# A change to a kernel

A Trainium2 kernel in raw Bass. Each change is traced through the code before it is run; then its result is given, and at the end why.

## The inputs

From the reference program:

~~~python
D_MODEL = 1024
BATCH = 1
SEQ = 512
DEPTH = 1
HEAD_DIM = 128
MIX_WIDTH = D_MODEL
GDN_WIDTH = MIX_WIDTH // 2
RET_WIDTH = MIX_WIDTH - GDN_WIDTH
GDN_HEADS = GDN_WIDTH // HEAD_DIM
RET_HEADS = RET_WIDTH // HEAD_DIM
SHORT_CONV = 4
FFN_CONV = 3
D_FF = ((8 * D_MODEL // 3 + 255) // 256) * 256
CHUNK = 64
RET_ROPE_BASE = 10000.0
EPS = 1e-6
IN_SPLITS = (GDN_WIDTH, GDN_WIDTH, GDN_WIDTH, GDN_WIDTH, GDN_HEADS, GDN_HEADS,
             RET_WIDTH, RET_WIDTH, RET_WIDTH, RET_WIDTH)
IN_COLS = 4 * GDN_WIDTH + 2 * GDN_HEADS + 4 * RET_WIDTH
DEPTH_2 = 2
HEAD_DIM_2 = 64
Q_HEADS = 8
KV_HEADS = 2
GROUP = Q_HEADS // KV_HEADS
ATTN_WIDTH = Q_HEADS * HEAD_DIM_2
KV_WIDTH = KV_HEADS * HEAD_DIM_2
WINDOW = 128
BLOCK = 128
POOL_WIDTH = D_MODEL - ATTN_WIDTH
POOL_WINDOWS = (2, 4, 8, 16)
POOL_GROUPS = len(POOL_WINDOWS)
POOL_GC = POOL_WIDTH // POOL_GROUPS
EVEN_IN = ATTN_WIDTH + 2 * KV_WIDTH + ATTN_WIDTH + POOL_WIDTH + POOL_WIDTH
CONV_WIDTH = D_MODEL
CONV_K = 31
def setup_inputs(seed=0):
    out = dict(first_inputs(seed))
    for name, value in second_inputs(seed + 1).items():
        if name != "x":
            out[name + "_2"] = value
    return out
def setup_inputs(seed=0):
    import zlib
    import numpy as np
    out = dict(_drawn_inputs(seed))
    spreads = {}
    factors = {'gdn_norm_w': 4.504, 'mlp_norm_w': 2.939, 'a_sinks_2': 3.802, 'c_ln_b_2': 4.766}
    for name, (base, spread) in spreads.items():
        noise = np.random.default_rng([zlib.crc32(name.encode()), seed]).standard_normal(out[name].shape)
        drawn = base * np.exp(spread * noise) if base else spread * noise
        out[name] = __import__('jax').numpy.asarray(drawn.astype(out[name].dtype))
    for name, factor in factors.items():
        out[name] = (out[name] * factor).astype(out[name].dtype)
    return out
~~~

## The kernel

This version passes the check below. Parts that the changes do not touch are left out, as marked.

~~~python
import math
from contextlib import ExitStack
import numpy as np
import concourse.bass as bass
from concourse import mybir
P = 128
S = 512
D = 1024
KT = D // P
NB = S // P
H = 4
GW = H * P
# ... lines 13 to 31 left out
MUL, ADD, SUB = ALU.mult, ALU.add, ALU.subtract
# ... lines 33 to 48 left out
              (1, 0, 0, 4), (1, 0, 4, 4), (1, 1, 0, 4), (1, 1, 4, 2), (1, 1, 6, 2),
              (2, 0, 0, 2), (2, 0, 2, 2), (2, 0, 4, 2), (2, 1, 0, 2), (2, 1, 2, 2), (2, 1, 4, 2))
FILL = {1: 0, 2: 1, 3: 2, 5: 3, 6: 4, 7: 5, 8: 6}
TAP_PHASES = 4
TAP_STEPS = 8
HEAD = TAP_PHASES * (TAP_STEPS - 1)
GPW = S + HEAD
CONV_AFTER = {2 * k + 4: k for k in range(KT)}
SHIFT_AFTER = 8
SQUARES_AT = {11: (0, 1), 13: (2, 3), 15: (4,), 17: (5,), 19: (6, 7)}
SUMS_AFTER = 20
REST_BANK = [4, 5, 4, 5, 6, 7, 4, 5]
RET_GAP = [21, 22, 23, 24]
DECAYED_AT = [20, 21, 23, 25]
ROTATED_AT = {16: (16,), 17: (17,), 18: (18,), 19: (19,), 21: (20,), 22: (21, 22), 23: (21, 23)}
BK = 8
LEVEL_AT = {21: 2, 22: 3, 23: 4, 24: 5}
FIRST_LEVEL = min(LEVEL_AT.values())
SILU_AT = {3: [0], 4: [1], 5: [2], 6: [3], 7: [4], 8: [5], 9: [6], 10: [7], 11: [8, 9], 12: [10, 11]}
T_AT = min(LEVEL_AT)
QUADS = (U1, U2, U6, U7)
WIDE = (12, U8, U8 + 4)
def unit_half(n):
    for q in QUADS:
        if 0 <= n - 2 * q < 8:
            return q + (n - 2 * q) % 4, (n - 2 * q) // 4
    return n // 2, n % 2
def halves_when_done(u):
    for q in QUADS:
        if 0 <= u - q < 4:
            return 2 * q + 5 + u - q
    for q in WIDE:
        if 0 <= u - q < 4:
            return 2 * q + 8
    return 2 * u + 2
def wide(u):
    return any(0 <= u - q < 4 for q in WIDE)
def split_when_free(p):
    if p == U5 // 2:
        return 2 * U5 - 7
    return 4 * p - 2 if 2 * (p - 2) in QUADS else 4 * (p - 1)
def m7(n):
    return M7 + n + (1 if n > SHIFT_AFTER else 0)
def squares_before(st):
    return 8 * (st if st < 3 else st - 1)
def group(p):
    return p if 2 * p < U5 else p - U5 // 2 + U4 // 2 + DOWN_GROUPS
def slot(p):
    return group(p) % 2
def loads_of_group(r):
    n = 0
    for q in range(r % 2, r + 1, 2):
        n += 0 if q < 2 else 1 if q == 2 else 3 if group(U6 // 2) <= q < group(U7 // 2) else 2
    return n
def loads_before(p):
    return loads_of_group(group(p))
def down_half(n):
    if not 2 * U4 <= n < 2 * U5:
        return None
    j, r = divmod(n - 2 * U4, DOWN_HALVES)
    if j == 0:
        return 0, FIRST_PAIR[r][0], r
    return j, min(r // 4, 2), r % 4 if r < 8 else r - 8
def build(nc, a, const, out):
    ctx = ExitStack()
    with ctx:
        base = (nc.sbuf_base + 31) // 32 * 32
        def at(name, shape, dt, off):
            return nc.alloc_sbuf_tensor_at(name, shape, dt, offset=base + off)
        def sem(name):
            return ctx.enter_context(nc.semaphore(name))
        RAW = at("raw", [P, 2, KT, 256], F32, 0)
        WH = at("w_hi", [P, 4, 4, P], F32R, 16384)
        WL = at("w_lo", [P, 4, 4, P], F32R, 24576)
        XA = at("x_a", [P, KT, 2, S], F32R, 32768)
        AR = 65536
# ... lines 125 to 130 stand in the diff
        VEC = PAR[:, 0:NVEC]
        GCW = PAR[:, 88:136].rearrange("p (i t) -> p i t", i=4)
        MCW = PAR[:, 136:268].rearrange("p (i t) -> p i t", i=3)
        DCW = PAR[:, 272:520].rearrange("p (i t) -> p i t", i=CK)
        RCOL = at("rstd_col", [P, NB], F32, G + 7200)
        CB = at("const_bias", [P, 4], F32, G + 7232)
        KQ = at("kq", [P, H, 2, S], F32, AR)
        V = at("v", [P, H, S], F32, AR + 16384)
        RV = at("ret_v", [P, H, NB, P], F32, AR + 24576)
        XT = at("x_t", [P, KT, S], F32, AR + 16384)
# ... lines 141 to 146 stand in the diff
        DIAG = at("k_gram_diagonal", [P, NB * H, P], F32, AR + 65536)
        QSQ = at("q_sq_and_o_sq", [P, H, S], F32, AR + 112640)
        EB = at("eb", [P, NB * H, P], F32, AR + 65536)
        XZ = at("xz", [P, NB, H, P], F32, AR + 73728)
        LB = at("lb", [P, NB * H, P], F32, AR + 73728)
        RR = at("rr", [P, H, S], F32, AR + 73728)
        VB = at("vb", [P, H, P], F32, AR + 81920)
        KD = at("kd", [P, H, P], F32, AR + 86016)
        UU = at("uu", [P, H, P], F32, AR + 90112)
        QD = at("qd", [P, H, P], F32, AR + 92160)
        ST8 = at("state", [P, H, P], F32, AR + 94208)
        CS = at("cos_sin", [P, 2, S], F32, AR + 96256)
        DR = at("ret_decay", [P, H, S], F32, AR + 100352)
        RQ = at("rq", [P, 2, S], F32, AR + 108544)
        RK = at("rk", [P, 2, S], F32, AR + 112640)
        RS = at("ret_s", [P, NB, P], F32, AR + 116736)
        RKT = at("ret_k_by_token", [P, 3, P], F32, AR + 118784)
        RST = at("ret_state", [P, 3, P], F32, AR + 120320)
        RQX = at("ret_q_decayed", [P, 2, 3, P], F32, AR + 121856)
        SC = at("scratch", [P, 4, S], F32, AR + 124960)
        MASK = at("masks", [P, 3 * P + 6 * 64], F32, AR + 133152)
        AB = at("ab", [16, S], F32, AR + 136224)
        ABR = at("ab_raw", [P, KT, 8], F32, AR + 138272)
        SM = at("small", [P, 12, 16], F32, G + 7264)
        ABW = at("ab_hi_lo", [P, KT, 16], F32R, AR + 116736)
        ABT = SM[:, 0:2, :].rearrange("p a b -> p (a b)").rearrange("p (c e) -> p c e", e=8)
        UPPER = MASK[:, 0:P]
        LOWER = MASK[:, P:2 * P]
        BLOCK = MASK[:, 2 * P:3 * P]
        EYEB = MASK[:, 3 * P:3 * P + BK]
        BLOCK32 = MASK[:, 3 * P + BK:3 * P + BK + 32]
        DQ = at("blocks_cut", [P, NB * H, 32], F32, AR + 73728)
        DH = at("blocks_half", [P, NB * H, 16], F32, AR + 73728 + 2048)
        DB = at("blocks", [P, NB * H, BK], F32, AR + 73728 + 3072)
        XD = at("blocks_inv", [P, NB * H, BK], F32, AR + 73728 + 4096)
# ... lines 182 to 187 stand in the diff
        KBETA = SM[:, 9, :]
        KSSQ = SM[:, 10, :]
        GC = SM[:, 4, :]
        EGC = SM[:, 5, :]
        BEN = SM[:, 6, :]
        KDC = SM[:, 7, :]
        SPR = SM[:, 8, :]
        SPM = SM[:, 9, :]
        SPB = SM[:, 10, :]
        ALD = SM[:, 11, 0:8]
        RES = at("res", [P, KT, S], F32, AR)
        XB = at("x_b", [P, KT, 2, S], F32R, AR + 16384)
        ACTS = at("mlp_act", [P, FT, 2, S], F32R, AR + 49152)
        XT2 = at("x_t2", [P, KT, S], F32, AR + 96256)
        SQ2 = at("sq2", [P, 2, S], F32, AR + 69632)
        XS2 = at("x_sums2", [P, 4, 2, 256], F32R, 32768 + 24576)
        XS3 = at("x_sums3", [P, 4, 2, 256], F32R, AR + 28672)
        XS4 = at("x_sums4", [P, 4, 2, 256], F32R, AR + 36864)
        XSUM = (ACTS[:, 0:4, :, 256:512], XS2[:, :, :, :], XS3[:, :, :, :], XS4[:, :, :, :])
        WSUM = at("w_sums", [P, 2, 4, P], F32, AR + 45056)
        XF = at("x_sums_f", [P, 5, 4, 256], F32, 32768)
        YSUM = at("y_sums", [P, 2, 256], F32, AR + 26624)
        CF = at("conv_f", [P, 4, S], F32, 32768 + 8256)
        PRODF = at("prod_f", [P, 2, S], F32, 32768 + 16448)
        SQ4B = at("sq4b", [P, 2, S], F32, AR + 16384)
        SQW = at("sq_weighted", [P, 2, S], F32, AR + 20480)
        ACCW = at("acc_weighted", [P, S], F32, AR + 24576)
        RFIN = at("rstd_final", [P, S], F32, AR + 26624)
        A3 = AR + 49152
        QS = at("q_s", [P, 4, S], F32, A3)
        KS = at("k_s", [P, S], F32, A3 + 8192)
        VS = at("v_s", [P, NB, P], F32, A3 + 10240)
        GA = at("ga", [P, 4, S], F32, A3 + 12288)
        GB = at("gb", [P, 4, S], F32, A3 + 20480)
        PL = at("pooled", [P, 4, S], F32, A3 + 28672)
        ALI = at("alibi", [P, QH, 256], F32, A3 + 36864)
        SB = at("scores", [P, 2, 4, 256], F32, A3 + 45056)
        PTS = at("probs_t", [P, 4, 2, P], F32, A3 + 53248)
        MIXF = at("mix_f", [P, 8, S], F32, A3 + 57344)
        PW = at("pool_w", [P, 4, P], F32, A3 + 73728)
        UPD = at("u_pad", [P, 3, S + 16], F32, A3 + 75776)
        ITAB = at("inv_cnt", [P, 4, 16], F32, A3 + 82112)
        AS = at("att_small", [P, 8, 8], F32, A3 + 82368)
        SINK = at("sink", [P, QH], F32, A3 + 82624)
        SQ3 = at("sq3", [P, 2, S], F32, A3 + 82656)
        Y = at("y", [P, KT, S], F32, A3 + 57344)
        GLU = at("glu", [P, 2, S], F32, A3)
        GH = at("glu_hi", [P, 2, GPW], F32R, A3 + 4096)
        GL = at("glu_lo", [P, 2, GPW], F32R, A3 + 8416)
        DCWH = at("tap_hi", [P, 32, KT], F32R, A3 + 12736)
        DCWL = at("tap_lo", [P, 32, KT], F32R, A3 + 13760)
        EYE32 = at("eye32", [P, 32], F32, A3 + 14784)
        CV = at("conv", [P, KT, S], F32, A3 + 17344)
        SQ5 = at("sq5", [P, KT, S], F32, AR + 16384 + 16384)
        TW0 = at("tap_w0", [P, 2, TAP_STEPS, P], F32R, A3 + 17344 + 8192)
        LSQ = at("ln_sq", [P, 2, S], F32, A3 + 33728)
        GT3 = at("gate3", [P, KT, S], F32, A3 + 57344)
        TW = at("tap_w", [P, 4, 2, TAP_STEPS, P], F32R, AR + 16384)
        ABUF = at("a_buf", [P, 4, S], F32, A3 + 41920)
        CT = at("c_t", [P, 2, S], F32, A3 + 50112)
        REST = at("x_by_token", [P, NB, D], F32, A3)
        YTOK = at("y_by_token", [P, NB, D], F32, A3 + 57344)
        WPOST = at("post_w", [P, D], F32, A3 + 75776)
        PS = ctx.enter_context(nc.psum_tensor("ps", [P, 8, S], F32))
        MX = PS[:, 4:8, :]
        MEAN = CT[:, 0, :]
        RPOST = PS[:, 6, :]
        YT = [PS[:, b, :] for b in (5, 7, 5, 7, 5, 7, 5, 4)]
        IN_PSUM = 5
        PRE1_STAT = PS[:, 6, :]
        DSUM = SQ3[:, 0, :]
        SSUM = SQ3[:, 1, :]
        LOGVAR = LSQ[:, 0, :]
        OFFSUM = PS[:, 7, :]
        RLN = PS[:, 6, :]
        raw_in = [sem("raw_in0"), sem("raw_in1")]
# ... lines 264 to 287 left out
        gu_ready, osq_added = sem("gu_ready"), sem("o_and_q_squares_added")
# ... lines 289 to 338 left out
        def f32(ap):
            return ap.bitcast(F32)
# ... lines 341 to 344 left out
        def _(sp):
# ... lines 346 to 381 left out
            sp.dma_start(ALD[:, 0:4], a["gdn_a_log"][0].rearrange("(a n) -> a n", a=1)
                         .broadcast_to([P, 4])).then_inc(c2_in, 16)
            sp.dma_start(ALD[:, 4:8], a["gdn_dt_bias"][0].rearrange("(a n) -> a n", a=1)
                         .broadcast_to([P, 4])).then_inc(c2_in, 16)
# ... lines 386 to 422 left out
            for p in range(U5 // 2, U6 // 2):
# ... lines 424 to 433 left out
                if j == 1:
# ... lines 435 to 439 left out
                    sp.dma_start(SINK[:, :], a["a_sinks_2"][0].rearrange("(a n) -> a n", a=1)
                                 .broadcast_to([P, QH])).then_inc(ali_in, 16)
# ... lines 442 to 451 left out
            for p in range(U7 // 2, U7 // 2 + 8):
# ... lines 453 to 458 left out
                if j == 2:
                    sp.wait_ge(op_src, 32)
                    sp.dma_start(WPOST[:, :], a["post_norm_2"][1:2, :].broadcast_to([P, D])) \
# ... lines 462 to 515 left out
        def _(gp):
            def split_lo(n, later=0):
                gp.wait_ge(w_hi, later + n + 1)
                nc.gpsimd.tensor_tensor(ring_half(WL, n), raw_half(n), f32(ring_half(WH, n)), SUB) \
# ... lines 520 to 523 left out
            nc.gpsimd.memset(ONES[:, :], 1.0).then_inc(ones_ready, 1)
# ... lines 525 to 527 left out
            for k in range(KT):
# ... lines 529 to 532 left out
                ins = nc.gpsimd.tensor_tensor(first_ring(WL, k), first_raw(k), f32(first_ring(WH, k)), SUB)
# ... lines 534 to 542 left out
            nc.gpsimd.tensor_tensor(LB[:, :, :], LOWER.unsqueeze(1).broadcast_to([P, 16, P]),
                                    KBETA.unsqueeze(2).broadcast_to([P, 16, P]), MUL).then_inc(lb_ready, 1)
# ... lines 545 to 547 left out
            def decayed_queries(h):
# ... lines 549 to 553 left out
                nc.gpsimd.tensor_tensor(RQX[:, h % 2, :, :], RQ[:, h % 2, P:S].rearrange("p (c i) -> p c i", c=3),
                                        DR[:, h, P:2 * P].unsqueeze(1).broadcast_to([P, 3, P]), MUL) \
# ... lines 556 to 564 left out
            def tap_parts_made():
# ... lines 566 to 576 left out
                nc.gpsimd.tensor_tensor(DCWL[:, 1:32, :], DCW[:, :, :], f32(DCWH[:, 1:32, :]), SUB) \
                    .then_inc(tap_parts, 1)
                gp.wait_ge(tap_parts, 9)
            def tap_weights(k, parts=(0, 1)):
# ... lines 581 to 587 left out
                for part in parts:
                    taps = (DCWH, DCWL)[part]
                    w = TW0[:, part, :, :] if k == 0 else TW[:, k % 4, part, :, :]
                    nc.gpsimd.tensor_tensor(w.rearrange("p j (q c) -> p (j q) c", c=32),
                                            EYE32[:, :].unsqueeze(1).broadcast_to([P, 32, 32]),
                                            f32(taps[:, :, k]).unsqueeze(2).broadcast_to([P, 32, 32]), MUL) \
# ... lines 594 to 614 left out
        def _(act):
# ... lines 616 to 620 left out
            def step(ins):
                steps[0] += 1
                ins.then_inc(achain, 1)
                act.wait_ge(achain, steps[0])
# ... lines 625 to 739 left out
            def copy_blocks():
# ... lines 741 to 745 left out
                nc.scalar.activation(XD[:, :, :], EYEB.unsqueeze(1).broadcast_to([P, 16, BK]), ACT.Copy) \
# ... lines 747 to 756 left out
            for u in range(U1, U2):
# ... lines 758 to 780 left out
                if u == 13:
# ... lines 782 to 793 left out
                    nc.scalar.activation(T[:, :, :], T[:, :, :], ACT.Exp).then_inc(dexp, 1)
# ... lines 795 to 1148 left out
        def _(dve):
# ... lines 1150 to 1152 left out
            def step(ins):
                steps[0] += 1
                ins.then_inc(dchain, 1)
                dve.wait_ge(dchain, steps[0] if late[0] is None else late[0] + steps[0])
            def tile_done(u):
                dve.wait_ge(half_done, halves_when_done(u))
            def operand_lo(f, src, dst_lo, dst_hi, scale=1.0):
                dve.wait_ge(op_hi, f + 1)
                v.scalar_tensor_tensor(out=dst_lo, in0=src, scalar=scale, in1=f32(dst_hi), op0=MUL, op1=SUB) \
# ... lines 1162 to 1171 left out
            def lastdim(ap):
                return ap.unsqueeze(2).broadcast_to([P, 16, P])
# ... lines 1174 to 1213 left out
            def level(l):
# ... lines 1215 to 1224 left out
                mask = MASK[0:i1, 3 * P + 64 * l:3 * P + 64 * (l + 1)].rearrange("p (b s) -> p b s", s=s) \
                    .unsqueeze(1).broadcast_to([i1, H, 64 // s, s])
# ... lines 1227 to 1229 left out
                for c in range(NB):
                    dve.wait_ge(txp_filled, n + c + 1)
                    u_ = half(TT[0:i1, 4 * c:4 * c + 4, :], 1)
                    v.tensor_tensor(u_, u_, part(4 + c, 256), SUB).then_inc(upd_done, 1)
            def level_by_halves(l):
                s = 2 << l
                n = 4 * (l - FIRST_LEVEL)
                mask = MASK[:, 3 * P + 64 * l:3 * P + 64 * l + 32].unsqueeze(1).broadcast_to([P, H, 32])
# ... lines 1238 to 1241 left out
                for c in range(NB):
                    dve.wait_ge(txp_filled, n + c + 1)
                    for r in (slice(0, 64), slice(64, P)):
                        u_ = TT[r, 4 * c:4 * c + 4, r].rearrange("p h (b two s) -> p h b two s", two=2, s=s) \
                            [:, :, :, 1, :]
                        ins = v.tensor_tensor(u_, u_, PS[r, 4 + c, 256:256 + P]
                                              .rearrange("p (h b s) -> p h b s", h=H, s=s), SUB)
                    ins.then_inc(upd_done, 1)
            def inverse_transposed():
                dve.wait_ge(t2_ready, 1)
                for c in range(NB):
                    v.transpose(TT[:, 4 * c:4 * c + 4, :], T[:, 4 * c:4 * c + 4, :]).then_inc(tt_ready, 1)
            def level_blocks(l):
                dve.wait_ge(upd_done, 4 * (l - FIRST_LEVEL))
                if l == 3:
                    for c in range(NB):
                        v.transpose(T[:, 4 * c:4 * c + 4, :], TT[:, 4 * c:4 * c + 4, :]).then_inc(t_taken, 1)
                if l == 4:
                    for r in (slice(0, 32), slice(64, 96)):
                        v.transpose(T[r, :, r], TT[r, :, r]).then_inc(t_taken, 1)
                if l == 5:
                    lo, hi = slice(0, 32), slice(32, 64)
                    v.transpose(T[hi, :, lo], TT[lo, :, hi]).then_inc(t_taken, 1)
                    v.transpose(T[hi, :, hi], TT[hi, :, hi]).then_inc(t_taken, 1)
            def by_block(ap):
                return ap.rearrange("p (b c) -> p b c", c=BK).unsqueeze(1).broadcast_to([P, 16, P // BK, BK])
            def cut_blocks():
                dve.wait_ge(blocks_cut, 4)
                step(v.tensor_tensor(DQ[:, :, :], DQ[:, :, :], BLOCK32.unsqueeze(1).broadcast_to([P, 16, 32]), MUL))
# ... lines 1271 to 1273 left out
                step(v.tensor_tensor(XD[:, :, 0:1], XD[:, :, 0:1], DB[:, :, 0:1], SUB))
            def eliminate(k):
# ... lines 1276 to 1278 left out
                                      [i // BK * BK + k for i in range(32)]))
                step(v.tensor_tensor(XP[:, :, 0:w], XS[:, :, 0:w],
                                     DB[:, :, k:k + 1].broadcast_to([P, 16, w]), MUL))
                step(v.tensor_tensor(XD[:, :, 0:w], XD[:, :, 0:w], XP[:, :, 0:w], SUB))
            def ret_scores(h):
                if h == 0:
                    dve.wait_ge(dr_in, 16)
                dve.wait_ge(rs_filled, 4 * h + 4)
                for c in (0, 2):
                    v.tensor_tensor(RS[:, c:c + 2, :], PS[:, 5, c * P:(c + 2) * P].rearrange("p (c i) -> p c i", c=2),
                                    DR[:, h, 0:P].unsqueeze(1).broadcast_to([P, 2, P]), MUL).then_inc(rs_ready, 2)
                dve.wait_ge(rk_filled, RK_FILLED0 + 2 * h + 2)
                dve.wait_ge(rk_copied, RK_COPIED0 + 2 * h + 2)
                for c in (1, 2):
                    if c == 2:
                        dve.wait_ge(rs_ready, 6 * h + 5)
                    v.scalar_tensor_tensor(out=RST[:, c, :], in0=RST[:, c - 1, :],
                                           scalar=float((1.0 - 2.0 ** (-5 - h)) ** P),
                                           in1=PS[:, 7, c * P:(c + 1) * P], op0=MUL, op1=ADD).then_inc(rs_ready, 1)
            def keys(c):
                kt = PS[:, 4, :].rearrange("p (h d) -> p h d", h=H)
                dve.wait_ge(tok_filled, 2 * c + 1)
                if c > 0:
                    state(c - 1)
                v.tensor_tensor(KD[:, :, :], kt, KDC[:, 4 * c:4 * c + 4].unsqueeze(2)
                                .broadcast_to([P, H, P]), MUL).then_inc(tokk_ready, 1)
                if c > 0:
                    v.tensor_tensor(QD[:, :, :], KQ[:, :, 1, c * P:(c + 1) * P],
                                    EB[:, 4 * c:4 * c + 4, :], MUL).then_inc(qd_ready, 1)
            def state(c):
                dve.wait_ge(so_filled, 2 * c + 2)
                for h in range(H):
                    ps = PS[:, 7, h * P:(h + 1) * P]
                    if c == 0:
                        ins = v.tensor_copy(ST8[:, h, :], ps)
                    else:
                        ins = v.scalar_tensor_tensor(out=ST8[:, h, :], in0=ST8[:, h, :],
                                                     scalar=EB[:, 4 * c + h, P - 1:P], in1=ps,
                                                     op0=MUL, op1=ADD)
                ins.then_inc(s_ready, 1)
            def corrected(c):
                dve.wait_ge(tokv_ready, 4 * (c + 1))
                dve.wait_ge(ks_filled, c)
                for h in range(H):
                    ins = v.scalar_tensor_tensor(out=VB[:, h, :], in0=PS[:, 6, h * P:(h + 1) * P],
                                                 scalar=BEN[:, 4 * c + h:4 * c + h + 1], in1=VB[:, h, :],
                                                 op0=MUL, op1=ADD)
                ins.then_inc(vb_corrected, 1)
            def add_output_squares(c, n):
                dve.wait_ge(rsq_ready, 3 if c == 0 else 4)
                q = QSQ[:, :, c * P:(c + n) * P]
                v.tensor_tensor(q, q, RR[:, :, c * P:(c + n) * P], ADD).then_inc(osq_added, 1)
            for u in range(U1, U2):
                if u == 4:
                    dve.wait_ge(ab_filled, 1)
                    v.tensor_tensor(AB[:, :], PS[0:16, 7, :], RSTD[0:16, :], MUL).then_inc(ab_rows, 1)
                if u == 8:
                    dve.wait_ge(abt_filled, 1)
                    dve.wait_ge(c2_in, 64)
                    abt = PS[:, 7, 0:64].rearrange("p (c two e) -> p c two e", two=2, e=8)
                    step(v.tensor_copy(ABT, abt[:, :, 0, :]))
                    step(v.tensor_tensor(ABT, ABT, abt[:, :, 1, :], ADD))
                    v.tensor_copy(RCOL[:, :], PS[:, 6, 0:NB]).then_inc(rcol_ready, 1)
                    spm, spr, spb = (x.rearrange("p (c h) -> p c h", h=H) for x in (SPM, SPR, SPB))
                    step(v.tensor_tensor(spr, ABT[:, :, 0:4],
                                         ALD[:, 4:8].unsqueeze(1).broadcast_to([P, NB, H]), ADD))
                    step(v.scalar_tensor_tensor(out=SPM, in0=SPR, scalar=-1.0, in1=SPR, op0=MUL, op1=ALU.min))
                    step(v.tensor_scalar(SPR, SPR, 0.0, None, ALU.max))
                    v.tensor_copy(spb, ABT[:, :, 4:8]).then_inc(sp_in, 1)
                if u == 12:
                    dve.wait_ge(sp_done, 1)
                    gg = GG.rearrange("p (c h) -> p c h", h=H)
                    spr = SPR.rearrange("p (c h) -> p c h", h=H)
                    step(v.tensor_tensor(SPR, SPR, SPM, ADD))
                    step(v.scalar_tensor_tensor(out=gg, in0=spr, scalar=-1.0,
                                                in1=ALD[:, 0:4].unsqueeze(1).broadcast_to([P, NB, H]),
# ... lines 1355 to 1362 stand in the diff
                    v.tensor_reduce(KSSQ, DIAG[:, :, :], AX.X, ADD).then_inc(kssq_ready, 1)
                if u == 13:
                    dve.wait_ge(gc_filled, 1)
                    v.tensor_copy(GC, PS[:, 4, 0:16]).then_inc(gc_ready, 1)
                    v.tensor_tensor(CS[:, 0, :], CS[:, 0, :], RSTD[:, :], MUL)
                    step(v.tensor_tensor(CS[:, 1, :], CS[:, 1, :], RSTD[:, :], MUL))
                    dve.wait_ge(rk_ready, 1)
                    step(v.tensor_tensor(VBETA, BETA, RKN, MUL))
                    v.tensor_tensor(KBETA, VBETA, RKN, MUL).then_inc(gb_ready, 1)
                    dve.wait_ge(gb_ready, 1)
                    dve.wait_ge(eb_ready, 1)
                    step(v.scalar_tensor_tensor(out=BEN, in0=KBETA, scalar=-1.0, in1=EGC, op0=MUL, op1=MUL))
                    dve.wait_ge(eb_ready, 2)
                    v.tensor_tensor(TT[:, :, :], MX16, lastdim(GC), SUB).then_inc(x1_ready, 1)
                    dve.wait_ge(x1_ready, 1)
                    v.tensor_scalar(T[:, :, :], TT[:, :, :], 0.0, None, ALU.min).then_inc(dmm_ready, 1)
                    v.tensor_scalar(M[:, :, :], TT[:, :, :], 0.0, None, ALU.max).then_inc(dmm_ready, 1)
                if u == 14:
                    dve.wait_ge(dexp, 1)
                    v.tensor_tensor(T[:, :, :], T[:, :, :], UPPER.unsqueeze(1).broadcast_to([P, 16, P]), MUL) \
                        .then_inc(dt_ready, 1)
                    dve.wait_ge(lb_ready, 1)
                    dve.wait_ge(dexp, 2)
                    step(v.tensor_tensor(M[:, :, :], M[:, :, :], LB[:, :, :], MUL))
                    v.tensor_tensor(M[:, :, :], GRAM[:, :, :], M[:, :, :], MUL).then_inc(m_ready, 1)
                if u == 16:
                    dve.wait_ge(m_ready, 1)
                    dve.wait_ge(dt_ready, 1)
                    v.tensor_copy(KDC.unsqueeze(2), T[:, :, P - 1:P])
                    dve.wait_ge(qk_filled, 1)
                    v.tensor_tensor(QKT[:, :, :], MX16, T[:, :, :], MUL).then_inc(qkt_ready, 1)
                    cut_blocks()
                    tile_done(16)
                    rotate_first(16)
                    for k in range(1, BK - 1):
                        eliminate(k)
                    dve.wait_ge(qkt_ready, 1)
                    v.tensor_tensor(T[:, :, :].rearrange("p a (b c) -> p a b c", c=BK),
                                    XD[:, :, :].unsqueeze(2).broadcast_to([P, 16, P // BK, BK]),
                                    by_block(BLOCK), MUL).then_inc(t2_ready, 1)
                if u in LEVEL_AT:
                    level(LEVEL_AT[u])
                if u in RET_GAP:
                    ret_scores(RET_GAP.index(u))
                if u + 1 in LEVEL_AT and u in LEVEL_AT:
                    level_blocks(LEVEL_AT[u + 1])
                if u in (24, 26, 28, 30):
                    keys((u - 24) // 2)
                if u == 31:
                    corrected(3)
                    add_output_squares(0, 3)
                    for h in range(H):
                        operand_lo(8 + h, RV[:, h, :, :].rearrange("p b i -> p (b i)"), XA[:, h, 1, :],
                                   XA[:, h, 0, :])
                if not 12 <= u < 16 and not 17 <= u < 24:
                    tile_done(u)
                if u == 0:
                    dve.wait_ge(rstd_ready, 1)
                if u < 12:
                    conv_tile(u)
                elif u < 16:
                    pass
                elif u < 24:
                    if u == 19:
                        inverse_transposed()
                    for n in ROTATED_AT.get(u, ()):
                        tile_done(n)
                        if n > 16 and (n, u) != (21, 23):
                            rotate_first(n)
                        if (n, u) != (21, 22):
                            rotate_second(n)
                else:
                    v.tensor_tensor(GT[:, u - 24, :], PS[:, u % 4, :], RSTD[:, :], MUL).then_inc(bank_free, 1)
                if u == 1:
                    dve.wait_ge(ab_in, 16)
                    v.tensor_copy(ABW[:, :, 0:8], ABR[:, :, :]).then_inc(ab_split, 1)
                    dve.wait_ge(ab_split, 1)
                    v.tensor_tensor(ABW[:, :, 8:16], ABR[:, :, :], f32(ABW[:, :, 0:8]), SUB).then_inc(ab_split, 1)
# ... lines 1441 to 1480 left out
            with dve.Fori(0, 11) as i:
# ... lines 1482 to 1501 left out
                for j in range(2):
# ... lines 1503 to 1505 left out
                    v.tensor_tensor(act_lo, PRODF[:, j, :], f32(act_hi), SUB).then_inc(ff_lo, 1)
# ... lines 1507 to 1512 left out
            def x_sum_lo(i):
                dve.wait_ge(xsum_hi, i + 1)
                v.tensor_tensor(XSUM[i][:, :, 1, :], XF[:, (1, 4, 2, 0)[i], :, :], f32(XSUM[i][:, :, 0, :]), SUB) \
                    .then_inc(xsum_lo, 1)
            def w_sums(j):
# ... lines 1518 to 1523 left out
                v.tensor_tensor(WSUM[:, 1, :, :], WSUM[:, 0, :, :], w11, SUB).then_inc(wsum_ready, 1)
                v.tensor_tensor(w21, w11, w21, SUB).then_inc(wsum_ready, 1)
            def last_w_sum(j):
# ... lines 1527 to 1529 left out
                v.tensor_tensor(WSUM[:, 0, :, :], RAW[:, g % 2, 4:8, 0:P], WSUM[:, 1, :, :], SUB) \
# ... lines 1531 to 1552 left out
            step(v.tensor_tensor(XF[:, 2, :, :], XF[:, 3, :, :], XF[:, 1, :, :], SUB))
            v.tensor_tensor(XF[:, 1, :, :], XF[:, 1, :, :], XF[:, 0, :, :], SUB).then_inc(xsum_f, 1)
            dve.wait_ge(xsum_f, 1)
            v.tensor_tensor(XF[:, 4, :, :], XF[:, 3, :, :], XF[:, 1, :, :], SUB).then_inc(xsum_f, 1)
# ... lines 1557 to 1560 left out
            v.tensor_tensor(XF[:, 0, :, :], XF[:, 0, :, :], XF[:, 4, :, :], SUB).then_inc(xsum_f, 1)
# ... lines 1562 to 1588 left out
            def scores(j):
# ... lines 1590 to 1599 left out
                step(v.tensor_tensor(AS[:, 3, 0:4], sink, AS[:, 0, 0:4], SUB))
                v.tensor_scalar(AS[:, 1, 0:4], AS[:, 0, 0:4], -1.0, None, MUL).then_inc(sc_ready, 1)
            def normalize(j):
# ... lines 1603 to 1607 left out
                v.tensor_tensor(sb, sb, AS[:, 4, 0:4].unsqueeze(2).broadcast_to([P, 4, 256 - lo]), MUL) \
                    .then_inc(p_ready, 1)
            def pool(g):
# ... lines 1611 to 1616 left out
                step(v.scalar_tensor_tensor(out=PL[:, g, :], in0=src[:, 16:], scalar=0.5 ** (g + 1),
                                            in1=UPD[:, 0, 16:], op0=MUL, op1=SUB))
                step(v.tensor_tensor(src[:, 16:32], src[:, 16:32], ITAB[:, g, :], MUL))
                v.tensor_tensor(PL[:, g, 0:16], src[:, 16:32], UPD[:, 0, 16:32], SUB).then_inc(pool_ready, 1)
# ... lines 1621 to 1696 left out
            def glu(k):
# ... lines 1698 to 1709 left out
                v.tensor_tensor(GL[:, k % 2, HEAD:], GLU[:, k % 2, :], f32(GH[:, k % 2, HEAD:]), SUB) \
# ... lines 1711 to 1727 left out
            def center(k):
                dve.wait_ge(dchain, steps[0])
                dve.wait_ge(cv_ready, k + 1)
                v.scalar_tensor_tensor(out=CV[:, k, :], in0=CV[:, k, :], scalar=vec("dw_b", k), in1=MEAN,
                                       op0=ADD, op1=SUB).then_inc(centered, 1)
# ... lines 1733 to 1744 left out
            def ln_statistics():
                dve.wait_ge(lnsum_filled, 2)
                dve.wait_ge(mean_squared, 1)
                step(v.scalar_tensor_tensor(out=ACC[:, :], in0=PS[:, 6, :], scalar=1.0 / D, in1=ACC[:, :],
                                            op0=MUL, op1=SUB))
# ... lines 1750 to 1842 left out
        def _(pe):
# ... lines 1844 to 1863 left out
            def deltanet_ssq():
# ... lines 1865 to 1868 left out
                for h in range(H):
                    mm(PS[:, 4 + h, :], ONES[:, :], QSQ[:, h, :], start=True, stop=True).then_inc(rssq_filled, 1)
# ... lines 1871 to 2029 left out
            def stat(st):
                pe.wait_ge(acc_done, squares_before(st) + 8)
                mm(PS[:, 7, :], ONES[:, :], ACC[:, :], start=True, stop=True).then_inc(stat_filled, 1)
            def attention_stat():
                pe.wait_ge(acc_done, squares_before(4) + 7)
                mm(PS[:, 7, :], ONES[:, :], ACC[:, :], start=True, stop=False)
                pe.wait_ge(sq_ready, squares_before(5))
                mm(PS[:, 7, :], ONES[:, :], SQ3[:, 1, :], start=False, stop=True).then_inc(stat_filled, 1)
            def pre1_stat():
                pe.wait_ge(acc5_ready, KT - 2)
                mm(PRE1_STAT, ONES[:, :], ACC[:, :], start=True, stop=True).then_inc(stat_filled, 1)
            def final_stats():
                stat(2)
                pe.wait_ge(accw_done, KT)
                mm(PS[:, 6, :], ONES[:, :], ACCW[:, :], start=True, stop=True).then_inc(stat_filled, 1)
            def rstd_columns(n):
                pe.wait_ge(rstd_ready, n)
                for b in range(NB):
                    ins = mm(PS[:, 6, b:b + 1], RSTD[0:1, b * P:(b + 1) * P], ONES[0:1, 0:1],
# ... lines 2049 to 2051 left out
            for _ in range(11):
                mm(PS[:, 7, 0:P], ONES[:, :], ONES[:, :], start=True, stop=True)
# ... lines 2054 to 2092 left out
            def level(l):
# ... lines 2094 to 2118 left out
                for c in range(NB):
                    pe.wait_ge(xs_ready, n + c + 1)
                    for h in range(H):
                        a_ = 4 * c + h
                        if l == 5:
                            ins = mm(PS[0:64, 4 + c, 256 + h * 64:256 + (h + 1) * 64], T[0:64, a_, 0:64],
                                     half(XZ[0:64, c, h, :], 1), start=True, stop=True)
                        else:
                            for r in halves:
                                ins = mm(PS[r, 4 + c, 256 + h * 32:256 + (h + 1) * 32], T[r, a_, r],
# ... lines 2129 to 2141 left out
                pe.wait_ge(o_ready, c)
                for h in range(H):
                    ins = mm(PS[:, 6, h * P:(h + 1) * P], KQ[:, h, 0, c * P:(c + 1) * P], ST8[:, h, :],
                             start=True, stop=True)
                ins.then_inc(ks_filled, 1)
            def new_values(c):
                pe.wait_ge(tokv_ready, 4 * (c + 1))
                if c >= 1:
                    pe.wait_ge(vb_corrected, c)
                    pe.wait_ge(s_ready, c)
                for h in range(H):
                    ins = mm(PS[:, 7, h * P:(h + 1) * P], TT[:, 4 * c + h, :], VB[:, h, :], start=True, stop=True)
                ins.then_inc(u_filled, 1)
            def out_and_state(c):
                pe.wait_ge(u_ready, c + 1)
                if c >= 1:
                    pe.wait_ge(qd_ready, c)
                    pe.wait_ge(vb_corrected, c)
                else:
                    pe.wait_ge(ro_ready, 4)
                for h in range(H):
                    o = PS[:, 6, h * P:(h + 1) * P]
                    ins = mm(o, UU[:, h, :], QKT[:, 4 * c + h, :], start=True, stop=(c == 0))
                    if c >= 1:
                        ins = mm(o, ST8[:, h, :], QD[:, h, :], start=False, stop=True)
                ins.then_inc(so_filled, 1)
                if c < NB - 1:
                    if c == 0:
                        pe.wait_ge(tokk_ready, 1)
                    for h in range(H):
                        ins = mm(PS[:, 7, h * P:(h + 1) * P], KD[:, h, :], UU[:, h, :], start=True, stop=True)
                    ins.then_inc(so_filled, 1)
            def ret_ssq(r):
                pe.wait_ge(rsq_ready, 1)
                pe.wait_ge(tokk_ready, r + 1)
                pe.wait_ge(tokv_ready, 4 * (r + 1))
                for h in range(2):
                    ins = mm(PS[:, 4 + h, :], ONES[:, :], RR[:, 2 * r + h, :], start=True, stop=True)
                ins.then_inc(rssq_filled, 1)
            for u in range(U1, U2):
                if 12 <= u < 15:
                    wide_half(2 * u, XA)
                    wide_half(2 * u + 1, XA)
                elif u == 15:
                    ret_value_blocks()
                elif u == 26:
                    unit(u, u, XA, between=lambda: new_values(0))
                elif u == 31:
                    unit(u, u, XA, between=lambda: key_state(3), third=lambda: new_values(3))
                else:
                    unit(u, u, XA)
                if u == 5:
                    pe.wait_ge(ab_split, 2)
                    pe.wait_ge(rstd_ready, 1)
                    for k in range(KT):
                        if k > 0:
                            mm(PS[0:8, 7, :], ABW[:, k, 0:8], XA[:, k, 1, :], start=False, stop=False)
                        ins = mm(PS[0:16, 7, :], ABW[:, k, :], XA[:, k, 0, :], start=k == 0, stop=k == KT - 1)
                        if k == 0:
                            mm(PS[0:8, 7, :], ABW[:, k, 0:8], XA[:, k, 1, :], start=False, stop=False)
                    ins.then_inc(ab_filled, 1)
                if u == 7:
                    pe.wait_ge(ab_rows, 1)
                    pe.wait_ge(ident_in, 16)
                    rstd_columns(1)
                    for c in range(NB):
                        ins = tr(PS[:, 7, 16 * c:16 * c + 16], AB[:, c * P:(c + 1) * P], IDENT[0:16, 0:16])
                    ins.then_inc(abt_filled, 1)
                if u == 12:
                    pe.wait_ge(conv_ready, 12)
                    pe.wait_ge(silu_done, 4)
                    pe.wait_ge(rcol_ready, 1)
                    for c in range(NB):
                        for h in range(H):
                            ins = mm(PS[:, 4 + c, h * P:(h + 1) * P], KQ[:, h, 0, c * P:(c + 1) * P],
                                     KQ[:, h, 0, c * P:(c + 1) * P], start=True, stop=True)
# ... lines 2218 to 2230 stand in the diff
                    pe.wait_ge(eb_ready, 2)
                    pe.wait_ge(silu_done, 8)
                    for c in range(NB):
                        for h in range(H):
                            ins = mm(PS[:, 4 + c, h * P:(h + 1) * P], KQ[:, h, 0, c * P:(c + 1) * P],
                                     KQ[:, h, 1, c * P:(c + 1) * P], start=True, stop=True)
                    ins.then_inc(qk_filled, 1)
                if u in LEVEL_AT:
                    heads = sum(g < u for g in RET_GAP)
                    if heads:
                        pe.wait_ge(ro_ready, heads)
                        pe.wait_ge(rs_ready, 6 * heads)
                    level(LEVEL_AT[u])
                if u in RET_GAP:
                    pe.wait_ge(qkt_ready, 1)
                    ret_head(RET_GAP.index(u))
                if u == 24:
                    pe.wait_ge(rs_ready, 24)
                    pe.wait_ge(upd_done, 16)
                    by_token(0)
                if u == 25:
                    ret_ssq(0)
                if u == 26:
                    pe.wait_ge(rr_ready, 1)
                    by_token(1)
                    out_and_state(0)
                if u == 27:
                    key_state(1)
                    ret_ssq(1)
                if u == 28:
                    new_values(1)
                    pe.wait_ge(rr_ready, 2)
                    by_token(2)
                    out_and_state(1)
                if u == 29:
                    key_state(2)
                if u == 30:
                    new_values(2)
                    by_token(3)
                    out_and_state(2)
                if u == 31:
                    out_and_state(3)
            for k in range(KT):
                unit(U2 + k, M2 + k, XA, fill=1 if k == 0 else None)
            unit(U3, M3, XB, fill=2)
            pe.wait_ge(rr_ready, 2 + H)
            stat(1)
            for j in range(1, 4):
                unit(U3 + j, M3 + j, XB)
            with pe.Fori(0, 10) as i:
                for j in range(4):
                    unit(U3 + 4 + j, M3 + 4 + j, XB, later=i * 8, mlater=i * 4)
            pe.wait_ge(ff_hi, 16)
            pe.wait_ge(ff_lo, 16)
            def part_product(n, out, x, first, last=True):
                for s_ in (w_hi, w_lo):
                    pe.wait_ge(s_, n + 1)
                for k in range(4):
                    ins = three(out, WH[:, n % 4, k, :], WL[:, n % 4, k, :], x[:, k, 0, :], x[:, k, 1, :],
                                first and k == 0, last and k == 3)
                return ins
            def seven_products(j):
                n = 2 * U4 + DOWN_HALVES * j + 8
                x11, x21, x22 = (ACTS[:, k0:k0 + 4, :, t0:t0 + 256] for k0, t0 in ((0, 0), (4, 0), (4, 256)))
                c1, c2 = (PS[:, (M4 + 2 * j + t) % 4, :] for t in range(2))
                pe.wait_ge(xsum_lo, 4)
                pe.wait_ge(bank_free, M4 + 2 * j)
                for i, (b, x) in enumerate(((4, x11), (5, XSUM[1]), (6, XSUM[0]), (7, XSUM[2]))):
                    ins = part_product(n + i, PS[:, b, 0:256], x, True)
                    ins.then_inc(half_done, 1)
                part_product(n + 4, c1[:, 0:256], x21, False, False).then_inc(half_done, 1)
                part_product(n + 5, c1[:, 256:512], x22, False).then_inc(half_done, 1)
                part_product(n + 6, c2[:, 0:256], XSUM[3], False).then_inc(half_done, 1)
            for i, (g, t, k0, kn) in enumerate(FIRST_PAIR):
                if g == 0 and k0 == 0:
                    pe.wait_ge(bank_free, M4 + t - 3)
# ... lines 2307 to 2386 left out
            for _ in range(17):
                mm(PS[:, 4, 0:P], ONES[:, :], ONES[:, :], start=True, stop=True)
# ... lines 2389 to 2406 left out
            def shift_mean():
                pe.wait_ge(bank_free, M7 + SHIFT_AFTER + 1 - 3)
                pe.wait_ge(shift_sum, 1)
                mm(PS[:, (M7 + SHIFT_AFTER + 1) % 4, :], ONES[:, :], ACC[:, :], start=True, stop=True) \
                    .then_inc(shift_filled, 1)
            def ln_sums():
                pe.wait_ge(cv_ready, KT)
                pe.wait_ge(dsum_ready, 1)
                mm(PS[:, 7, :], ONES[:, :], DSUM, start=True, stop=True).then_inc(lnsum_filled, 1)
                pe.wait_ge(lsq_added, KT - 1)
                mm(PS[:, 6, :], ONES[:, :], SSUM, start=True, stop=True).then_inc(lnsum_filled, 1)
# ... lines 2418 to 2444 left out
def constants():
# ... lines 2446 to 2470 left out
    return {
# ... lines 2472 to 2476 left out
        "inv_cnt": np.broadcast_to((1.0 / cnt).astype(f)[None], (P, 4, 16)).copy(),
# ... lines 2478 to 2480 left out
def by_partition(x):
    return x.reshape(-1, P).T
def laid_out(inputs):
    x = {name: np.ascontiguousarray(inputs[name]) for name in _AS_GIVEN}
    x["a_sinks_2"] = np.ascontiguousarray(x["a_sinks_2"][:, SCORE_ORDER])
    x["x"] = np.ascontiguousarray(inputs["x"][0].T.reshape(KT, P, S).transpose(1, 0, 2))
# ... lines 2487 to 2514 left out
~~~

## The check

Each version is built for the chip and then run in the instruction-level simulator with its race detector on. The run must end, and the outputs must be finite and agree with the reference within bounds. A version can fail by a data race, a semaphore race, a deadlock, NaN or inf, wrong values, a read of memory that it has not written, or a refusal by the build. The simulator fills memory that was never written with NaN and refuses most reads of bytes that still belong to an earlier tile.

## Change 1, to the kernel above

~~~diff
--- before.py
+++ after.py
@@ -125,6 +125,7 @@
         G = 204800
         IDENT = at("ident", [P, P], F32, G)
         ONES = at("ones", [P, P], F32, G + 512)
+        ONESR = at("ones_r", [P, P], F32R, G + 512)
         RSTD = at("rstd", [P, S], F32, G + 1024)
         ACC = at("acc", [P, S], F32, G + 3072)
         PAR = at("params", [P, NPAR], F32, G + 5120)
@@ -141,6 +142,8 @@
         GT = at("gates", [P, 8, S], F32, AR + 32768)
         M = at("m", [P, NB * H, P], F32, AR + 32768)
         T = at("t", [P, NB * H, P], F32, AR + 40960)
+        GUH = at("decay_steps_hi", [P, NB * H, P], F32R, AR + 40960)
+        GUL = at("decay_steps_lo", [P, NB * H, P], F32R, AR + 32768)
         TT = at("tt", [P, NB * H, P], F32, AR + 49152)
         QKT = at("qkt", [P, NB * H, P], F32, AR + 57344)
         GRAM = at("k_gram", [P, NB * H, P], F32, AR + 57344)
@@ -182,6 +185,9 @@
         XS = at("row_spread", [P, NB * H, BK], F32, AR + 73728 + 5120)
         XP = at("row_product", [P, NB * H, BK], F32, AR + 73728 + 6144)
         GG = SM[:, 2, :]
+        SMR = at("small_r", [P, 12, 16], F32R, G + 7264)
+        GGH = SMR[:, 5, :]
+        GGL = SMR[:, 4, :]
         BETA = SM[:, 3, :]
         RKN = SM[:, 0, :]
         VBETA = SM[:, 1, :]
@@ -1355,8 +1361,12 @@
                                                 op0=MUL, op1=MUL))
                     step(v.tensor_scalar(SPB, SPB, 1.0, None, ADD))
                     step(v.reciprocal(BETA, SPB))
-                    v.tensor_tensor(T[:, :, :], UPPER.unsqueeze(1).broadcast_to([P, 16, P]), lastdim(GG), MUL) \
-                        .then_inc(gu_ready, 1)
+                    step(v.tensor_copy(GGH, GG))
+                    step(v.tensor_tensor(GGL, GG, f32(GGH), SUB))
+                    v.tensor_tensor(GUH[:, :, :], UPPER.unsqueeze(1).broadcast_to([P, 16, P]), lastdim(f32(GGH)),
+                                    MUL).then_inc(gu_ready, 1)
+                    v.tensor_tensor(GUL[:, :, :], UPPER.unsqueeze(1).broadcast_to([P, 16, P]), lastdim(f32(GGL)),
+                                    MUL).then_inc(gu_ready, 1)
                     dve.wait_ge(g_copied, 1)
                     step(v.tensor_tensor(DIAG[:, :, :], GRAM[:, :, :],
                                          IDENT[:, :].unsqueeze(1).broadcast_to([P, 16, P]), MUL))
@@ -2218,13 +2228,15 @@
                     ins.then_inc(g_filled, 1)
                 if u == 13:
                     pe.wait_ge(g_copied, 1)
-                    pe.wait_ge(gu_ready, 1)
+                    pe.wait_ge(gu_ready, 2)
                     mm(PS[:, 4, 0:16], UPPER, GG, start=True, stop=True).then_inc(gc_filled, 1)
                     for c in (1, 2, 3, 0):
                         if c == 0:
                             pe.wait_ge(gc_ready, 1)
-                        ins = mm(PS[:, 4 + c, :], ONES[:, :],
-                                 T[:, 4 * c:4 * c + 4, :].rearrange("p h i -> p (h i)"), start=True, stop=True)
+                        mm(PS[:, 4 + c, :], ONESR[:, :],
+                           GUH[:, 4 * c:4 * c + 4, :].rearrange("p h i -> p (h i)"), start=True, stop=False)
+                        ins = mm(PS[:, 4 + c, :], ONESR[:, :],
+                                 GUL[:, 4 * c:4 * c + 4, :].rearrange("p h i -> p (h i)"), start=False, stop=True)
                     ins.then_inc(gcb_filled, 1)
                 if u == 14:
                     pe.wait_ge(x1_ready, 1)
~~~

### Trace

1. The hunks, in order.
- Hunk 1: `ONESR`, F32R, at G + 512, the same bytes as `ONES` (F32).
- Hunk 2: `GUH`, F32R, at AR + 40960 over `T`; `GUL`, F32R, at AR + 32768 over `M` and `GT`. Each is [128, 16, 128], 8192 bytes per partition.
- Hunk 3: `SMR`, F32R, over `SM` at G + 7264; `GGH` is row 5, `GGL` is row 4.
- Hunk 4, VectorE at u == 12: writes `GGH` and `GGL`, then `GUH` and `GUL`; `gu_ready` is incremented twice; the write of `T` goes away.
- Hunk 5, TensorE at u == 13: waits `gu_ready` >= 2; two accumulated matmuls per bank 4 + c, with `ONESR` stationary.

2. Space. No new bytes are used. `GUH` covers 40960 to 49152 and `GUL` covers 32768 to 40960, the exact extents of `T` and `M`. `SMR` has the shape and offset of `SM`.

3. Semaphore `gu_ready`. Can the wait for 2 be met early? Both increments of 1 sit on VectorE engine instructions, and the only printed wait asks for the total, 2. Each increment fires when its instruction completes, so 2 means both tensors are written.

4. VectorE neighbours. `GG` is written under `step`. `step(v.tensor_copy(GGH, GG))` and `step(v.tensor_tensor(GGL, GG, f32(GGH), SUB))` each wait on `dchain`, so `GUH` and `GUL` read finished values. The two products write disjoint bytes. `steps[0]` counts the two extra steps itself. If `late[0]` holds a fixed constant, it is set in lines left out; the printed formula adds `steps[0]` either way.

5. PSUM groups. The order is c = 1, 2, 3, 0, which gives banks 5, 6, 7, 4. Each gets `start=True, stop=False`, then `start=False, stop=True`, over all 512 columns. The Trainium skill, "PSUM — Partial Sum Buffer", states that the first matmul clears the written-bits of its bank and a later one adds where bits are set, and that matmuls complete in program order. The first matmul sets all 512 columns and the second adds. Bank 4 still waits on `gc_ready` >= 1 before overwriting the 16 columns that `GC` is copied from. `gcb_filled` rides on the last matmul. Arithmetically, the column sums of UPPER·hi plus UPPER·lo give the old sums of UPPER·GG.

6. Aliases in `SM`. Row 4 is `GC` and row 5 is `EGC`. Does a write of either land before the reads of `GGL` and `GGH`? `v.tensor_copy(GC, PS[:, 4, 0:16])` follows `dve.wait_ge(gc_filled, 1)`. That increment comes from a matmul issued after `pe.wait_ge(gu_ready, 2)`, so `GC` overwrites `GGL` after the `GUL` product has completed. The write of `EGC` is in lines left out. The printed wait on its reader is `eb_ready` >= 1, and an exponential of `GC` can only follow the copy above. `GG` in row 2 is untouched and still feeds `mm(PS[:, 4, 0:16], UPPER, GG, ...)`.

7. `GUL` over `M`. The later write `v.tensor_scalar(M, TT, 0.0, None, ALU.max)` follows `dve.wait_ge(eb_ready, 2)` and `x1_ready`. The instruction between them reads `MX16`, banks 4 to 7, which already had to be ordered after `gcb_filled`. That increment now follows the last read of `GUL`, so the write of `M` comes after those reads. The same chain covers `T` over `GUH`. `GT` is first written at u = 24. Earlier users of bytes AR + 32768 to 40960: `XT` spans AR + 16384 to 32768 and stops just short. Whether `conv_tile` uses that range for u < 12 is in lines left out, and it is not guessed at.

8. Who writes `ones_r`? The only printed writer of G + 512 is `nc.gpsimd.memset(ONES[:, :], 1.0).then_inc(ones_ready, 1)`, which writes under the name `ones` with dtype F32. The diff adds no write under `ONESR`. Its first access is the read in `mm(PS[:, 5, :], ONESR[:, :], GUH[:, 4:8, :] ...)` at c = 1. Ordering is sound, since TensorE used `ONES` in its warm-up matmuls long before. The name is the problem: `ONESR` is a separate allocation from `alloc_sbuf_tensor_at`, not a bitcast view like `f32(...)`. Its bytes were last written as tile `ones` and are still read as `ONES` in `stat` and `deltanet_ssq`.

9. Contrast with the other new names. `GUH`, `GUL`, `GGH` and `GGL` are each written under their own name, by a VectorE instruction with an F32R output, before the first read. `ABW` is produced the same way by `tensor_copy(ABW[:, :, 0:8], ...)`. `ONESR` alone lacks such a writer. The simulator refuses most reads of bytes that still belong to an earlier tile, and this read fits that description on every schedule.

10. Operand legality. Both matmul operands are F32R, the output is fp32 PSUM of 512 columns, one bank, which the printed `ABW`/`XA` matmul also has in form. Could the build refuse first, because an F32R operand comes from an F32 memset with no rounding producer? The value 1.0 needs no rounding, and the Trainium skill does not say whether the back end checks the producer of an F32R operand. The hi/lo splits throughout the kernel write their F32R tensors through an F32R output, so such a check is possible, but the printed lines do not show it.

11. A side effect of `SMR`. It is a second tensor over all of `SM`, but only rows 4 and 5 are written through it. `GC` and `EGC` are later rewritten under `small` before they are read, as step 6 shows for `GC`. Rows 0 to 3 and 6 to 11 keep their writer `small`.

12. Weighing. Semaphores, PSUM groups and the `M`, `T` and `GC` aliases close on printed lines. The open fault is the read of `ONESR`, a tensor never written under its name, at the first new matmul into bank 5. By the printed code it is met on every schedule. A build refusal over the F32R producer would come earlier but rests on unknown builder behaviour, so it ranks second. The forecast is that the simulator refuses the read of `ones_r` as bytes that belong to `ones`.

Verdict before the run: it reads memory that it has not written, or goes out of bounds (chance of passing: 22 in 100).

### Result

The version read memory that it had not written, or went out of bounds.

~~~text
RuntimeError: Attempt to read data for sbuf tensor ones_r_55 (id: 12) accessed memory that's potentially conflicting with
  - ones_54 (line 117, 
~~~

## Trying a fix

Steps 8 and 9 found this: `ones_r_55` is `ONESR`, and its bytes at G + 512 belong to `ones_54`; the message breaks off after "line 117, ". `ONESR` needs its own bytes and an F32R write, leaving `ONES` intact for its later readers.

~~~diff
--- before.py
+++ after.py
@@ -126,5 +126,5 @@
         IDENT = at("ident", [P, P], F32, G)
         ONES = at("ones", [P, P], F32, G + 512)
-        ONESR = at("ones_r", [P, P], F32R, G + 512)
+        ONESR = at("ones_r", [P, P], F32R, AR + 123392)
         RSTD = at("rstd", [P, S], F32, G + 1024)
         ACC = at("acc", [P, S], F32, G + 3072)
@@ -1362,4 +1362,5 @@
                     step(v.tensor_scalar(SPB, SPB, 1.0, None, ADD))
                     step(v.reciprocal(BETA, SPB))
+                    step(v.tensor_copy(ONESR[:, :], ONES[:, :]))
                     step(v.tensor_copy(GGH, GG))
                     step(v.tensor_tensor(GGL, GG, f32(GGH), SUB))
~~~

The copy writes `ones_r` through an F32R output, and `gu_ready` at 2 follows it. AR + 123392 to 123904 lies in the second half of `RQX`, past the end of `QSQ` at 120832. The new risk is the later write of `RQX`, whose waits are left out; its rotated queries likely follow `qk_filled`, after the reads. A fault hidden in the F32R aliases is a smaller risk. Chance of passing: 82 in 100.

The patched version passed the check.

The patch only quiets the check: `ONESR` now has bytes apart from `ONES`, shared in time with `RQX`, and its own write, while by the code the matmuls read the same 1.0 as before. The cost is one more VectorE copy. The try's "needs its own bytes" is too strong: by the code, a bitcast view of one tensor would also give writer and readers one name. The `RQX` order was a guess at left-out lines; the simulator reported no race there. The patched version was not run on a chip.

## Why change 1 failed

The deciding rule comes from the check, not from a skill page: the simulator refuses most reads of bytes that still belong to an earlier tile, and the matmul's read of `ONESR` is one of them. Before the change, the printed readers of G + 512 used `ONES`, the name that the memset wrote. By the code, the failing version would read fp32 1.0 from those bytes under either name.

On a chip. Only the checker objects to this; by the code and the pages no harm to the result on a chip follows (not run).

The trace in hindsight. Step 8 decided it: "The diff adds no write under `ONESR`", with step 9 applying the simulator's rule. One sentence says too much: step 12 has the `M` and `T` aliases close on printed lines, but step 7's order from `gcb_filled` to the writes of `M` and `T` runs through `eb_ready`, whose increments are left out.

Step 10's doubt is settled for the failing version: it was built and reached the simulator's refusal, so the build did not refuse an F32R operand over an F32 memset. The patched version does not test this again for `ONESR`, since it writes `ONESR` through an F32R output.

Steps 4, 6 and 7 reach into left-out lines: `late[0]`, the write of `EGC`, the link from `gcb_filled` to `eb_ready`, and `conv_tile`'s bytes. The aliases `GUH`, `GUL`, `GGH` and `GGL` stand in the patched version and raised nothing in the simulator.

To carry over. When a change adds a second allocation over bytes of an existing one, whatever its dtype, check that the bytes it reads are written under the new name before that read. A bitcast view of the one tensor keeps the writer and the reader on the same tile; a second `at(...)` does not.
